# A change to a kernel

A Trainium2 kernel in raw Bass. Each change is traced through the code before it is run; then its result is given, and at the end why.

## The inputs

From the reference program:

~~~python
D_MODEL = 1024
BATCH = 1
SEQ = 256
DEPTH = 1
N_HEADS_DIL = 6
N_HEADS_MOBA = 6
N_HEADS_MEM = 4
N_HEADS_MIX = N_HEADS_DIL + N_HEADS_MOBA + N_HEADS_MEM
HEAD_DIM = D_MODEL // N_HEADS_MIX
W_DIL = N_HEADS_DIL * HEAD_DIM
W_MOBA = N_HEADS_MOBA * HEAD_DIM
W_MEM = N_HEADS_MEM * HEAD_DIM
MIX_WIDTH = W_DIL + W_MOBA + W_MEM
IN_WIDTH = 3 * W_DIL + 3 * W_MOBA + W_MEM
DIL_CONFIGS = ((128, 1), (512, 4), (2048, 16))
BAND_BLOCK = 128
MOBA_BLOCK = 256
MOBA_TOPK = 3
MOBA_QBLOCK = 128
MEM_LEN = 256
PEER_HEADS = 8
PEER_NKEYS = 128
PEER_EXPERTS = PEER_NKEYS * PEER_NKEYS
PEER_TOPK = 16
PEER_DKEY = 256
PEER_CHUNK = 128
RMS_EPS = 1e-6
NEG_INF = -1e30
DEPTH_2 = 2
RW_HEADS = 8
RW_HEAD = 64
RW_DIM = RW_HEADS * RW_HEAD
RW_LORA_W = 64
RW_LORA_A = 64
RW_LORA_G = 128
RW_SPLITS = [RW_DIM, 2 * RW_DIM, 3 * RW_DIM, 3 * RW_DIM + RW_LORA_W,
             3 * RW_DIM + RW_LORA_W + RW_LORA_A]
SG_GROUPS = 4
SG_CHUNK = 128
SG_GROUP_DIM = 128
AB_MIX_DIM = RW_DIM + SG_DIM
def setup_inputs(seed=0):
    out = dict(first_inputs(seed))
    for name, value in second_inputs(seed + 1).items():
        if name != "x":
            out[name + "_2"] = value
    return out
def setup_inputs(seed=0):
    import zlib
    import numpy as np
    out = dict(_drawn_inputs(seed))
    spreads = {}
    factors = {'qg_dil': 3.283,
     'kg_dil': 3.652,
     'qg_moba': 3.013,
     'kg_moba': 2.864,
     'qg_mem': 2.923,
     'kg_mem': 2.816,
     'og_dil': 2.992,
     'og_moba': 2.738,
     'og_mem': 3.03,
     'rw_w2_2': 5.317,
     'rw_a0_2': 3.235,
     'rw_k_k_2': 4.996,
     'rw_k_a_2': 4.716,
     'rw_gn_g_2': 8.0,
     'rw_gn_b_2': 8.0,
     'sg_ln_g_2': 8.0,
     'sg_ln_b_2': 8.0,
     'mla_q_norm_2': 8.0,
     'mla_kv_norm_2': 8.0,
     'moe_b_group_2': 4.831,
     'moe_b_expert_2': 8.0}
    for name, (base, spread) in spreads.items():
        noise = np.random.default_rng([zlib.crc32(name.encode()), seed]).standard_normal(out[name].shape)
        drawn = base * np.exp(spread * noise) if base else spread * noise
        out[name] = jnp.asarray(drawn.astype(out[name].dtype))
    for name, factor in factors.items():
        out[name] = (out[name] * factor).astype(out[name].dtype)
    return out
~~~

## The kernel

This version passes the check below. Parts that the changes do not touch are left out, as marked.

~~~python
from collections import deque
from contextlib import ExitStack, contextmanager
import math
import numpy as np
import concourse.bass as bass
from concourse import mybir
ALU = mybir.AluOpType
ACT = mybir.ActivationFunctionType
F32 = mybir.dt.float32
F32R = mybir.dt.float32r
U32 = mybir.dt.uint32
AX = mybir.AxisListType.X
P = 128
S = 256
NT = S // P
D = 1024
DC = D // P
# ... lines 18 to 24 left out
PH, PK, TOPK = 8, 128, 16
ROWS = PH * TOPK
# ... lines 27 to 29 left out
GROUP_SLOTS = TOPK
# ... lines 31 to 38 left out
NG, NPG = 4, 8
NE = NG * NPG
FF = 512
PAIRS = 2 * S
# ... lines 43 to 63 left out
    c["iota"] = np.tile(np.arange(PAIRS + P, dtype=np.float32), (P, 1))
# ... lines 65 to 70 left out
    group = np.arange(DC) // 3
# ... lines 72 to 74 left out
    rows, units = np.arange(2 * P // 16)[:, None, None], np.arange(16)[None, :, None]
# ... lines 76 to 97 left out
    at, parts, n = {}, [], 0
    for k, v in c.items():
        v = np.ascontiguousarray(v, dtype=np.float32)
        at[k] = (n, v.shape[1])
# ... lines 102 to 114 left out
    at, n = {}, 0
    for name, _, _, cols in vector_columns():
        at[name] = (n, cols)
# ... lines 118 to 120 left out
    def __init__(self, nc, name):
        self.sem = nc.alloc_semaphore(name=name)
        self.count = self.start = 0
    def up(self, n=1):
        self.count += n
        return self.sem
    def at(self, n):
        return self.start + n
# ... lines 129 to 131 left out
    def __init__(self, k, slots):
        self.k, self.slots = k, slots
        self.sources = []
        self.issued = self.free = 0
        self.rings = []
        self.next = deque((n, None) for n in range(slots))
        self.at, self.turn, self.places = {}, {}, {}
        self.used = [0] * MOST_SLOTS
        self.landed = [Signal(k.nc, f"weights_landed_{slots}_{i}") for i in range(MOST_SLOTS)]
    def add(self, aps):
        first = len(self.sources)
# ... lines 143 to 159 left out
    def view(self, n, kc, cols):
        return self.slot(n)[:, 0:kc * cols].rearrange("p (k n) -> p k n", k=kc)
    def load(self, sp):
        n = self.issued
        i, _ = self.next.popleft()
        self.next.append((i, n))
        self.at[n], self.places[n] = i, self.memory(i)
# ... lines 167 to 174 left out
    def wait_landed(self, pe, n):
        pe.wait_ge(self.landed[self.at[n]].sem, 16 * self.turn[n])
# ... lines 177 to 181 left out
    def prefetch(self, sp, end, first, freed, held=0, most=MOST_SLOTS, used=None):
        used = used or self.k.products
        self.free = end
        for _ in range(most * (end - first + 1)):
# ... lines 186 to 193 left out
    def refill(self, sp, most=MOST_SLOTS):
        for _ in range(most):
# ... lines 196 to 198 left out
class Kernel:
    def __init__(self, nc, dram, ctx):
        self.nc, self.dram, self.ctx, self.allocated = nc, dram, ctx, 0
# ... lines 202 to 205 left out
        self.products = signal("products")
        self.dve_evacuated = signal("dve_evacuated")
        self.act_evacuated = signal("act_evacuated")
        self.dve_step = signal("dve_step")
        self.act_step = signal("act_step")
        self.small_loaded = signal("small_loaded")
        self.x_landed = signal("x_landed")
        self.mem_landed = signal("mem_landed")
        self.masks_landed = signal("masks_landed")
# ... lines 215 to 227 left out
        self.places_ready = signal("places_ready")
        self.scores_ready = signal("scores_ready")
        self.scores_read = signal("scores_read")
        self.shift_ready = signal("shift_ready")
# ... lines 232 to 235 left out
        self.exps_ready = signal("exps_ready")
# ... lines 237 to 255 left out
        self.rows_indexed = signal("rows_indexed")
# ... lines 257 to 301 left out
        self.ps = ctx.enter_context(nc.psum_tensor("banks", [P, 8, 512], F32))
        self.streams = [WeightStream(self, n) for n in (FIRST_SLOTS, SLOTS)]
        self.stream = self.streams[0]
        self.const_at, _ = shape_constants()
# ... lines 306 to 310 left out
        self.slots_T = self.sb("slots_T", [P, 3, S])
# ... lines 312 to 314 left out
        self.stream.rings = [self.sb("weight_ring", [P, self.stream.slots, SLOT], ctx=self.ring_place)]
    def sb(self, name, shape, dt=F32, ctx=None):
        self.allocated += 1
        return (ctx or self.ctx).enter_context(self.nc.sbuf_tensor(f"{name}_{self.allocated}", shape, dt))
# ... lines 319 to 324 left out
    def const(self, name, rows=P):
        a, n = self.const_at[name]
        return self.dram["consts"][0:rows, a:a + n]
    def col(self, name, i, rows=P):
        a, _ = self.col_at[name]
        return self.cols_sb[0:rows, a + i:a + i + 1]
    def cols(self, name, rows=P):
        a, n = self.col_at[name]
        return self.cols_sb[0:rows, a:a + n]
    def v(self, ins):
        ins.then_inc(self.dve_step.up(), 1)
        self.nc.vector.wait_ge(self.dve_step.sem, self.dve_step.count)
# ... lines 337 to 353 left out
def run_products(k, units, tiles=(0, 0), beside=None, loads=(), most=MOST_SLOTS):
# ... lines 355 to 357 left out
    for tile, _, who, copies in units:
# ... lines 359 to 408 left out
def mm(k, out, lhsT, rhs, start=True, stop=True):
    return k.nc.tensor.matmul(out, lhsT, rhs, start=start, stop=stop)
def copy_out(k, out, rows, cols, scale=None, cols0=0, rows0=0):
# ... lines 412 to 421 left out
def token_products(k, xT, kc, tile, cols, c0, width, out, who=None, copy=None):
    units = []
    for tt in range(NT):
        def prod(ps, kk, tt=tt):
# ... lines 426 to 429 left out
        units.append((tile, [lambda ps, kk=kk, prod=prod: prod(ps, kk) for kk in range(kc)],
                      who or "va"[tt % 2], [cp]))
# ... lines 432 to 436 left out
class HighLow:
    PIECES = 4
    def __init__(self, k, tiles, x, c):
        self.k, self.tiles, self.x = k, tiles, x
        self.x_high, self.x_low = (k.sb(f"inputs_{n}", [P, DC, S], F32R, ctx=c)[:, :, :] for n in ("high", "low"))
        self.parts = [k.sb(f"weights_{n}", [P, self.PIECES, 2, 512], F32R, ctx=c) for n in ("high", "low")]
# ... lines 443 to 482 left out
def split_features(k, first, tiles, x, out, scale=None, loads=()):
# ... lines 484 to 539 left out
def norm_and_turn(k, x, gb, loads, products=None, hT=None, out=None, logits=None, eps=1e-5):
    nc = k.nc
    with ExitStack() as c:
# ... lines 543 to 546 left out
        if products:
            xT, first = products
            parts = HighLow(k, [first, first + 1], xT, c)
            done = {(0, 0): 4, (1, 0): 4, (0, 1): 5, (1, 1): 6}
        with k.stage() as block:
# ... lines 552 to 621 left out
            def _(dve):
                v = nc.vector
                def summed(tt, j):
                    if products:
                        dve.wait_ge(k.products.sem, k.products.at(done[tt, j]))
                        k.v(v.scalar_tensor_tensor(out=half_of(tt, j), in0=half_of(tt, j), scalar=ALPHA,
                                                   in1=k.ps[:, 2 * tt + j, :], op0=ALU.mult, op1=ALU.add))
                    v.bn_stats(st[:, tt, j, :], half_of(tt, j) if products else k.ps[:, 2 * tt + j, :]
                               ).then_inc(k.half_summed.up(), 1)
# ... lines 631 to 688 left out
def attention(k, heads, pairs_out, beside=lambda pool, h: None):
# ... lines 690 to 696 left out
    SCORES, DIAGS = LAG + 2, LAG
    with ExitStack() as c:
        sc = k.sb("scores", [P, SCORES, 2 * S], ctx=c)
# ... lines 700 to 705 left out
        with k.stage() as block:
# ... lines 707 to 710 left out
            def _(pe):
                def scores(i):
                    if i >= BANKS:
                        pe.wait_ge(k.exps_ready.sem, k.exps_ready.at(NT * (i - BANKS + 2)))
                    for tt in range(NT):
                        for n in range(len(heads[i][0])):
                            for h in (i, i + 1):
                                q, kt = heads[h][0][n], heads[h][1][n]
                                last = mm(k, score(h, tt), q[:, tt * P:(tt + 1) * P], kt[:, 0:width(h, tt)],
                                          n == 0, n == len(heads[i][0]) - 1)
                                if tt == NT - 1 and n == len(heads[i][0]) - 1:
                                    last.then_inc(k.scores_ready.up(), 1)
# ... lines 723 to 755 left out
            def _(dve):
                v = nc.vector
                def shifted(h):
# ... lines 759 to 826 left out
def first_projections(k, x, tiles, q_T, k_T, vs, masks, biases, groups):
    nc, sb = k.nc, k.sb
    UNITS, VALUES, BANKS, HEADS = 16, 6, 6, 16
    is_q = lambda u: u < 3 or 6 <= u < 9 or u in (12, 13)
    pair = lambda u: (u if u < 3 else u - 3 if u < 9 else u - 6 if u < 14 else u - 8)
# ... lines 832 to 854 left out
    products = {("unit", u): u + 1 for u in range(UNITS)}
# ... lines 856 to 859 left out
    with ExitStack() as c:
# ... lines 861 to 866 left out
        squares = sb("head_squares", [P, 3, S], ctx=c)
# ... lines 868 to 882 left out
        with k.stage() as block:
# ... lines 884 to 897 left out
            def _(pe):
# ... lines 899 to 912 left out
                def unit(u):
                    for turned, first in (("x_turn", 0), ("mem_turn", 14)):
                        if u == first:
                            pe.wait_ge(k.dve_evacuated.sem, k.dve_evacuated.at(served[turned, 3]))
                    src_high, src_low = xT if u < 14 else memT
                    ps = placed_at(("unit", u))
                    pe.wait_ge(k.weights_high.sem, k.weights_high.at(u + 1))
                    for ch in range(DC):
                        mm(k, ps[:, 0:S], part(w_high, u)[:, ch, :], src_high[:, ch, :], ch == 0, False)
                        mm(k, ps[:, 0:S], part(w_high, u)[:, ch, :], src_low[:, ch, :], False, False)
                    pe.wait_ge(k.weights_low.sem, k.weights_low.at(u + 1))
                    for ch in range(DC):
                        last = mm(k, ps[:, 0:S], part(w_low, u)[:, ch, :], src_high[:, ch, :], False, ch == DC - 1)
                    last.then_inc(k.products.up(), 1)
# ... lines 927 to 943 left out
                def summed(u):
                    pe.wait_ge(k.squares_ready.sem, k.squares_ready.at(u + 1))
                    mm(k, k.ps[0:HEADS, BANKS + u // 8, 0:S], sums_of[:, u % 8, :], squares[:, u % 3, :], u % 8 == 0,
                       u % 8 == 7).then_inc(k.sums_ready.up(), 1)
# ... lines 948 to 975 left out
            def _(dve):
# ... lines 977 to 986 left out
                    dve.wait_ge(k.act_evacuated.sem, k.act_evacuated.at(served[("unit", u)]))
# ... lines 988 to 1009 left out
                def weight_low(n):
                    dve.wait_ge(k.weights_high.sem, k.weights_high.at(n + 1))
                    v.tensor_tensor(part(w_low, n), raw(n), part(w_high, n), ALU.subtract).then_inc(k.weights_low.up(), 1)
                dve.wait_ge(k.small_loaded.sem, k.small_loaded.at(16 * 4))
# ... lines 1014 to 1051 left out
            def _(act):
# ... lines 1053 to 1062 left out
                def unit(u):
                    act.wait_ge(k.products.sem, k.products.at(products[("unit", u)]))
                    nc.scalar.activation(dst(u), bank(("unit", u))[:, 0:S], ACT.Copy).then_inc(k.act_evacuated.up(), 1)
                def values(n):
                    _, _, width, c0 = value[n // 2]
                    act.wait_ge(k.products.sem, k.products.at(products[("value", n)]))
                    nc.scalar.activation(vs[:, n % 2, c0:c0 + width], bank(("value", n))[:, 0:width],
                                         ACT.Copy).then_inc(k.act_evacuated.up(), 1)
                def turned_high(item):
                    dve_turns = item[1] + 1 + (4 if item[0] == "mem_turn" else 0)
                    act.wait_ge(k.rows_turned.sem, k.rows_turned.at(dve_turns))
                    for j in range(2):
                        src, gain_, high, _ = turned_of(item, j)
                        nc.scalar.activation(high, src, ACT.Copy, scale=gain_).then_inc(k.inputs_high.up(), 1)
                def weight_high(n):
# ... lines 1078 to 1083 left out
                    nc.scalar.activation(part(w_high, n), raw(n), ACT.Copy).then_inc(k.weights_high.up(), 1)
# ... lines 1085 to 1096 left out
                act.wait_ge(k.shift_ready.sem, k.shift_ready.at(1))
# ... lines 1098 to 1105 left out
                act.wait_ge(k.shift_ready.sem, k.shift_ready.at(2))
# ... lines 1107 to 1110 left out
                act.wait_ge(k.shift_ready.sem, k.shift_ready.at(3))
# ... lines 1112 to 1122 left out
                act.wait_ge(k.shift_ready.sem, k.shift_ready.at(4))
# ... lines 1124 to 1127 left out
                values(3)
                weight_high(27)
# ... lines 1130 to 1136 stand in the diff
        q_T = sb("queries_T", [P, H_MIX // 2, S], ctx=c)
        k_T = sb("keys_T", [P, H_MIX // 2, S], ctx=c)
        masks = sb("attention_constants", [P, 3, P + S], ctx=c)
        biases = sb("dilated_biases", [P, H_DIL, P + S], ctx=c)
        groups = sb("mixed_groups", [P, 3 * (DC + P)], ctx=c)
        group_norm = sb("mixed_group_norms", [3, S], ctx=c)
        first_projections(k, x, tiles, q_T, k_T, vs, masks, biases, groups)
        mixed = sb("mixed_T", [P, DC, S], ctx=c)
        squares = sb("mixed_squares_T", [P, DC, S], ctx=c)
# ... lines 1146 to 1155 left out
        def squared(pool, h):
            if h >= 7 and h % 2 or h == H_MIX - 1:
                for p in range((h - 7) // 2, H_MIX // 2 if h == H_MIX - 1 else (h - 5) // 2):
                    pool.wait_ge(k.heads_taken.sem, k.heads_taken.at(p + 1))
# ... lines 1160 to 1167 stand in the diff
        rows_of = groups[0:3, 3 * DC:].rearrange("p (g n) -> p g n", g=3)
# ... lines 1169 to 1178 stand in the diff
                def projected(tt, j):
                    if tt == 0:
                        k.stream.wait_landed(pe, first + j)
                    w = k.stream.view(first + j, DC, 512)
# ... lines 1183 to 1196 left out
                for ch in range(DC):
                    last = mm(k, k.ps[0:3, 4, 0:S], of_group[:, ch, :], squares[:, ch, :], ch == 0, ch == DC - 1)
                last.then_inc(k.sums_ready.up(), 1)
                pe.wait_ge(k.norms_ready.sem, k.norms_ready.at(1))
                for g in range(3):
                    mm(k, k.ps[:, 5 + g, 0:S], rows_of[:, g, :], group_norm[:, :]).then_inc(k.norms_spread.up(), 1)
                projected(0, 0)
# ... lines 1204 to 1209 stand in the diff
            def _(dve):
                v = nc.vector
                def summed(tt, j):
                    dve.wait_ge(k.products.sem, k.products.at(2 * tt + j + 1))
                    v.tensor_tensor(half_of(tt, j), half_of(tt, j), k.ps[:, 2 * tt + j, :],
                                    ALU.add).then_inc(k.half_summed.up(), 1)
                def scaled(tt):
                    dve.wait_ge(k.row_sums.sem, k.row_sums.at(2 * (tt + 1)))
                    k.v(v.tensor_tensor(f[:, tt, 0:1], f[:, tt, 0:1], f[:, tt, 1:2], ALU.add))
                    v.tensor_scalar(f[:, tt, 0:1], f[:, tt, 0:1], 1.0 / D, 1e-6, ALU.mult,
                                    ALU.add).then_inc(k.shift_ready.up(), 1)
# ... lines 1221 to 1223 left out
                def taken(tt, j):
                    dve.wait_ge(k.rows_turned.sem, k.rows_turned.at(2 * tt + j + 1))
                    gains = k.cols("g_ffn")[:, 4 * j:4 * j + 4].unsqueeze(2).to_broadcast([P, 4, P])
                    v.tensor_tensor(hT[:, 4 * j:4 * j + 4, tt * P:(tt + 1) * P],
                                    k.ps[:, 4 + 2 * tt + j, :].rearrange("p (c n) -> p c n", c=4), gains,
                                    ALU.mult).then_inc(k.dve_evacuated.up(), 1)
                dve.wait_ge(k.sums_ready.sem, k.sums_ready.at(1))
                v.tensor_scalar(group_norm[:, :], k.ps[0:3, 4, 0:S], 1e-6, None, ALU.add).then_inc(k.shift_ready.up(), 1)
                dve.wait_ge(k.norms_rooted.sem, k.norms_rooted.at(1))
                v.reciprocal(group_norm[:, :], group_norm[:, :]).then_inc(k.norms_ready.up(), 1)
                for ch in range(DC):
                    dve.wait_ge(k.norms_spread.sem, k.norms_spread.at(1 + ch // 3))
                    v.scalar_tensor_tensor(out=mixed[:, ch, :], in0=mixed[:, ch, :], scalar=k.col("og_dil", ch),
                                           in1=k.ps[:, 5 + ch // 3, 0:S], op0=ALU.mult,
                                           op1=ALU.mult).then_inc(k.norms_applied.up(), 1)
                summed(0, 0)
                summed(0, 1)
                scaled(0)
# ... lines 1242 to 1248 stand in the diff
            @block.scalar
            def _(act):
                act.wait_ge(k.shift_ready.sem, k.shift_ready.at(1))
# ... lines 1252 to 1257 stand in the diff
                        nc.scalar.activation(square[:, j, :], half_of(tt, j), ACT.Square,
                                             accum_out=f[:, tt, j:j + 1]).then_inc(k.row_sums.up(), 1)
                    act.wait_ge(k.shift_ready.sem, k.shift_ready.at(tt + 2))
                    nc.scalar.activation(f[:, tt, 0:1], f[:, tt, 0:1], ACT.Sqrt).then_inc(k.norms_rooted.up(), 1)
def top16(k, lists, between):
    v = k.nc.vector
    steps = [lambda a, b, t, i: v.max(t[:, 0:8], a),
             lambda a, b, t, i: v.max_index(i[:, 0:8], t[:, 0:8], a),
             lambda a, b, t, i: v.match_replace(b, t[:, 0:8], a, -3e38),
             lambda a, b, t, i: v.max(t[:, 8:16], b),
             lambda a, b, t, i: v.max_index(i[:, 8:16], t[:, 8:16], b)]
    for n, step in enumerate(steps):
        for item in lists:
            step(*item).then_inc(k.dve_step.up(), 1)
# ... lines 1272 to 1277 stand in the diff
    def __init__(self, k, c, index, slots):
        self.k, self.index, self.slots = k, index, slots
        self.pick = k.sb("token_of_half", [P, HALF_P], ctx=c)
        self.h = k.sb("h_rows", [P, NT, D], ctx=c)
        self.rows = [k.sb(f"{n}_rows", [P, m, D], ctx=c) for n, m in zip("uv", BUFFERS_OF)]
        self.dots = k.sb("row_dots", [P, ROW_BUFFERS], ctx=c)
        self.squashed = k.sb("row_dots_squashed", [P, ROW_BUFFERS], ctx=c)
        self.gate = k.sb("row_gates", [P, ROW_BUFFERS, HALF_P], ctx=c)
    @staticmethod
    def place(j):
        group, n = divmod(j, GROUP_SLOTS)
        return group % NT, group // NT * GROUP_SLOTS + n
    def landed(self, eng, which, j):
        turn, b = divmod(j, BUFFERS_OF[which])
        eng.wait_ge(self.k.row_landed[which][b], 16 * (turn + 1))
    def gather(self, pool, which, j):
        k, b, (tt, slot) = self.k, j % BUFFERS_OF[which], self.place(j)
        pool.indirect_dma_start(self.rows[which][:, b, :], None, k.dram[("peer_u_rows", "peer_v_rows")[which]],
                                bass.IndirectOffsetOnAxis(ap=self.index[:, tt, slot:slot + 1], axis=0)
                                ).then_inc(k.row_landed[which][b], 16)
# ... lines 1298 to 1313 stand in the diff
    def dot(self, dve, j):
# ... lines 1315 to 1330 left out
        k, b, (tt, slot) = self.k, j % ROW_BUFFERS, self.place(j)
# ... lines 1332 to 1337 left out
    def add(self, pe, j):
        k, b, (tt, slot) = self.k, j % ROW_BUFFERS, self.place(j)
        self.landed(pe, 1, j)
        pe.wait_ge(k.row_gates_ready.sem, k.row_gates_ready.at(j + 1))
        top, low = slice(0, HALF_P), slice(HALF_P, P)
        for tokens, half, places in ((top, 0, top), (low, 0, low), (top, 1, low), (low, 1, top)):
            last = k.nc.tensor.matmul(k.ps[places, 2 * tt + half, :], self.gate[tokens, b, :],
# ... lines 1345 to 1351 stand in the diff
        memT = sb("memory_2_T", [P, DC, S], ctx=c)
        sub = sb("sub_keys_T", [P, 2, PH, PK], ctx=c)
        qT = sb("peer_queries_T", [P, 2, 2, S], ctx=c)
        sc = sb("sub_scores", [P, PH, NT, 2, PK], ctx=c)
        k.stream.more_slots(sb("one_more_first_slot", [P, 1, SLOT], ctx=c))
        units = []
        for h in range(PH):
            for side in range(2):
                units.append(feature_products(k, hT, DC, tiles["w_peer_q"] + h // 2, 512, (2 * (h % 2) + side) * P, P,
                                              [(qT[:, h % 2, side, :], 0, P)], "a"))
# ... lines 1362 to 1365 left out
            units.append((None, prods, "a", [copy_out(k, sc[:, h, :, :, :].rearrange("p t s n -> p (t s n)"), P, 512)]))
        kv = [(sb("xa_k_T", [P, DC, S], ctx=c), sb("xa_v", [P, NT, D], ctx=c)) for _ in range(2)]
        for layer, (k_T, v_rows) in enumerate(kv):
            t0 = tiles["xa_kv"] + 4 * layer
            for j in range(2):
                for m in range(4):
                    units.append(feature_products(k, memT, DC, t0 + j, 512, m * P, P, [(k_T[:, 4 * j + m, :], 0, P)], "a"))
# ... lines 1373 to 1432 stand in the diff
            sp.dma_start(iota[:, :], k.const("iota")[:, 0:TOPK]).then_inc(k.small_loaded.up(16), 16)
            sp.dma_start(memT[:, :, :], k.dram["mem_2_T"]).then_inc(k.small_loaded.up(16), 16)
        def store_kv(sp):
            for layer, (k_T, v_rows) in enumerate(kv):
                sp.wait_ge(k.act_evacuated.sem, k.act_evacuated.at(24 + 12 * (layer + 1)))
# ... lines 1438 to 1451 stand in the diff
        @block.sync
        def _(sp):
            loads(sp)
            k.stream.prefetch(sp, tiles[1], tiles[0], freed, len(units))
            store_kv(sp)
# ... lines 1457 to 1468 left out
        def _(dve):
            done = 0
            def step(limit=g.COUNT):
                nonlocal done
                if done + g.AHEAD < limit or limit == g.COUNT:
                    g.dot(dve, done + g.AHEAD)
                    g.weigh(dve, done)
# ... lines 1476 to 1493 stand in the diff
                step()
        @block.tensor
        def _(pe):
            seen = set()
            def unit(n):
                tile, products, _, _ = units[n]
                if tile is None:
                    pe.wait_ge(k.act_evacuated.sem, k.act_evacuated.at(n))
                elif n >= 4:
                    pe.wait_ge(k.act_evacuated.sem, k.act_evacuated.at(n - 3))
                if tile is not None and tile not in seen:
                    k.stream.wait_landed(pe, tile)
                    seen.add(tile)
# ... lines 1507 to 1522 stand in the diff
                                       (k.ps[0:HALF_P, 2 * tt + 1, :], k.ident[:, HALF_P:], 1),
# ... lines 1524 to 1531 stand in the diff
                    unit(beside[j])
                g.add(pe, j)
        @block.scalar
        def _(act):
            def evacuate(n):
# ... lines 1537 to 1556 stand in the diff
def first_block(k, tiles):
    nc, sb = k.nc, k.sb
# ... lines 1559 to 1566 stand in the diff
def store(k, pairs, wait=True):
    with k.stage() as block:
# ... lines 1569 to 1575 left out
    nc, sb = k.nc, k.sb
# ... lines 1577 to 1589 left out
def rw_shape(k, shapes, name, rows=P):
# ... lines 1591 to 1594 left out
def rwkv_front(k, tiles, hT, cat_T, scratch, AR, rows, decay_end, bonus_v, gates_T, gained_T, shapes, early, late):
    nc, sb = k.nc, k.sb
# ... lines 1597 to 1600 left out
    with ExitStack() as c:
# ... lines 1602 to 1621 left out
        squares = Kt[:, :, :].rearrange("p m (g n) -> p (m g) n", n=P)
# ... lines 1623 to 1630 left out
        place = lambda t, m: t[:, :] if t is lows or t is sgl else t[:, m, :]
        tile_of = lambda u: t0 + (u // 2 if u < 4 else 2 if u < 6 else 3 + (u - 6) // 4)
        freed = {t0: 2, t0 + 1: 4, t0 + 2: 6, t0 + 3: 10, t0 + 4: 14, t0 + 5: 18}
        with k.stage() as block:
# ... lines 1635 to 1638 left out
            def _(pool):
# ... lines 1640 to 1642 left out
                pool.wait_ge(k.small_loaded.sem, k.small_loaded.at(LOADS))
# ... lines 1644 to 1647 left out
            def _(pe):
                def unit(u):
                    t = tile_of(u)
                    if u in (0, 2, 4, 6, 10, 14):
                        k.stream.wait_landed(pe, t)
                    if 6 <= u < 10:
                        pe.wait_ge(k.unit_scaled.sem, k.unit_scaled.at(u - 5))
                    elif u >= 10:
                        pe.wait_ge(k.unit_shifted.sem, k.unit_shifted.at(u - 9))
                    ps = k.ps[:, u % 6, :]
                    if u < 4:
                        w = k.stream.view(t, DC, 512)
                        for kk_ in range(DC):
                            last = mm(k, ps, hT[:, kk_, (u % 2) * P:(u % 2 + 1) * P], w[:, kk_, :], kk_ == 0, kk_ == DC - 1)
                    else:
                        cols, c0 = (256, (u - 4) * P) if u < 6 else (512, (u - 6) % 4 * P)
                        w = k.stream.view(t, DC, cols)
                        for kk_ in range(DC):
                            last = mm(k, ps[:, 0:S], w[:, kk_, c0:c0 + P], hT[:, kk_, :], kk_ == 0, kk_ == DC - 1)
                    last.then_inc(k.products.up(), 1)
# ... lines 1668 to 1674 left out
                def lora(which, b, emptied, n):
                    pe.wait_ge(k.small_loaded.sem, k.small_loaded.at(LOADS))
# ... lines 1677 to 1884 left out
            def _(dve):
                v = nc.vector
                def shifted(u):
# ... lines 1888 to 1976 left out
    nc, sb = k.nc, k.sb
# ... lines 1978 to 2177 left out
def mla_heads(k, hT, t0, ones, trig, swap, mask, q_T, k_T, v):
# ... lines 2179 to 2182 left out
    unit = {name: u for u, name in enumerate(names)}
# ... lines 2184 to 2188 left out
    with ExitStack() as c:
        low = k.sb("mla_low_T", [P, 4, S], ctx=c)
        key = k.sb("mla_key_rope_T", [P, S], ctx=c)
        squares = k.sb("mla_squares", [P, 4, S], ctx=c)
# ... lines 2193 to 2197 left out
        with k.stage() as block:
# ... lines 2199 to 2203 left out
            def _(pe):
# ... lines 2205 to 2220 left out
                def summed(i):
                    ps = begin(f"sum{i}")
                    pe.wait_ge(k.squares_ready.sem, k.squares_ready.at(2 * i + 2))
                    for n in range(2):
                        last = mm(k, ps[:, 0:S], ones, squares[:, 2 * i + n, :], n == 0, n == 1)
                    last.then_inc(k.products.up(), 1)
# ... lines 2227 to 2368 left out
    sb = k.sb
# ... lines 2370 to 2384 left out
    nc, sb = k.nc, k.sb
# ... lines 2386 to 2399 left out
def moe(k, x, layer, tiles, router, logits, hT, gb, loads, ninth, late_slot, hT_out, out):
    nc, sb = k.nc, k.sb
    first = tiles[f"moe{layer}"]
# ... lines 2403 to 2646 left out
    def __init__(self, k, c):
        self.window = k.sb("window_rows_T", [P, 2, DC, W], ctx=c)
        self.silu = k.sb("silu_out", [P, 2, HALF], ctx=c)
        self.hid = k.sb("expert_hidden", [P, 2, HALF], ctx=c)
        self.hid_T = k.sb("expert_hidden_T", [P, 2, 2, P], ctx=c)
        self.outs = k.sb("expert_outputs", [P, 2, 512], ctx=c)
        self.share = k.sb("gate_of_window_row", [P, 2, S], ctx=c)
        self.part = k.sb("gate_parts", [P, 2, S], ctx=c)
UP_BANK, DOWN_BANK, TURN_BANK = 4, 6, 7
def up_products(k, ps, window, flat):
    for ch in range(DC):
# ... lines 2658 to 2662 left out
        last = k.nc.tensor.transpose(ps[:, m * P:(m + 1) * P], hidden_chunk(hid, m), k.ident)
# ... lines 2664 to 2671 left out
    for tt in range(NT):
# ... lines 2673 to 2679 left out
    landed, rows_in, gate, up, silu_in, gated, turned, copied, down, evacuated, parted, shared, combined = (
        nc.alloc_semaphore(name=f"late_{n}_{layer}") for n in
        ("landed", "rows_in", "gate", "up", "silu_in", "gated", "turned", "copied", "down", "evacuated", "parted",
         "shared", "combined"))
# ... lines 2684 to 2888 left out
    nc, sb = k.nc, k.sb
    x = k.x
    with ExitStack() as c:
        spare = sb("gain_bias_h_T", [P, 6 * D], ctx=c)
        gb = spare[:, 0:2 * D].rearrange("p (a n) -> p a n", a=2)
        hT = spare[:, 2 * D:4 * D].rearrange("p (c n) -> p c n", c=DC)
# ... lines 2895 to 2938 left out
        st, tiles = k.stream, {}
# ... lines 2940 to 2943 left out
        tiles["w_out"] = st.add(columns(wt("w_out")))
        tiles["w_peer_q"] = st.add(columns(wt("w_peer_q")))
        for layer in range(2):
            tiles.setdefault("xa_kv", st.add(columns(wt("xa_wkv_2", layer))))
# ... lines 2948 to 2983 left out
    for name, src, rows, n in vector_columns():
# ... lines 2985 to 2994 left out
    dram = {n: nc.dram_tensor(f"in_{n}", a.shape, F32, kind="ExternalInput").ap() for n, a in arrays.items()}
    for n, shape in (("xa_k_T", [2, P, DC, S]), ("xa_v", [2, P, NT, D])):
        dram[n] = nc.dram_tensor(n, shape, F32, kind="Internal").ap()
# ... lines 2998 to 3002 left out
~~~

## The check

Each version is built for the chip and then run in the instruction-level simulator with its race detector on. The run must end, and the outputs must be finite and agree with the reference within bounds. A version can fail by a data race, a semaphore race, a deadlock, NaN or inf, wrong values, a read of memory that it has not written, or a refusal by the build. The simulator fills memory that was never written with NaN and refuses most reads of bytes that still belong to an earlier tile. The race detector takes semaphore waits and drains, with what follows from them, as order. Queue order serves between TensorE's matmuls and transposes, except in the row-tile case below; on another engine it does not order a compute instruction's write after an earlier compute instruction's read, whatever the distance. It also counts as data races, when nothing orders them, two engines on one PSUM bank and 32-partition quadrant, reads included; two matmuls from different row tiles of one tiling mode into one bank and quadrant; and two Pool instructions in which different Q7 cores both read or both write the same 16 partitions, the cores being counted from each operand's start partition. A wait on an engine's compute instruction covers its earlier compute instructions. Most reads of SBUF or PSUM bytes last written under another tensor's name are refused, padding included.

## Change 1, to the kernel above

~~~diff
--- before.py
+++ after.py
@@ -1130,7 +1130,7 @@
                 values(4)
                 values(5)
                 act.wait_ge(k.groups_landed.sem, k.groups_landed.at(16))
-def first_block_attention(k, x, tiles, hT):
+def first_block_attention(k, x, tiles, hT, row_index):
     nc, sb = k.nc, k.sb
     with ExitStack() as c:
         vs = sb("values", [P, NT, HD * H_MIX], ctx=c)
@@ -1160,8 +1160,8 @@
                     nc.gpsimd.tensor_tensor(squares[:, p, :], mixed[:, p, :], mixed[:, p, :],
                                             ALU.mult).then_inc(k.group_squares.up(), 1)
         attention(k, heads, lambda p: mixed[:, p, :], squared)
-        mixed_out(k, x, mixed, squares, groups, group_norm, tiles["w_out"], hT)
-def mixed_out(k, x, mixed, squares, groups, group_norm, first, hT):
+        mixed_out(k, x, mixed, squares, groups, group_norm, tiles["w_out"], hT, row_index)
+def mixed_out(k, x, mixed, squares, groups, group_norm, first, hT, row_index):
     nc = k.nc
     with ExitStack() as c:
         of_group = groups[:, 0:3 * DC].rearrange("p (c g) -> p c g", g=3)
@@ -1169,10 +1169,12 @@
         f = k.sb("x_factors", [P, NT, 2], ctx=c)
         diag = k.sb("x_diagonals", [P, NT, P], ctx=c)
         square = k.sb("x_squares", [P, 2, 512], ctx=c)
+        group = FirstGroup(k, c, first + 2, hT, row_index)
         half_of = lambda tt, j: x[:, tt, j * 512:(j + 1) * 512]
         with k.stage() as block:
             @block.sync
             def _(sp):
+                group.loads(sp)
                 k.stream.prefetch(sp, first + 2, first, {first: 3, first + 1: 4})
             @block.tensor
             def _(pe):
@@ -1204,6 +1206,8 @@
                 projected(0, 1)
                 projected(1, 0)
                 turned(0)
+                group.products(pe)
+                group.score_products(pe)
                 projected(1, 1)
                 turned(1)
             @block.vector
@@ -1242,7 +1246,13 @@
                 summed(1, 0)
                 taken(0, 0)
                 taken(0, 1)
-                summed(1, 1)
+                hooks = 0
+                def between():
+                    nonlocal hooks
+                    hooks += 1
+                    if hooks == 5:
+                        summed(1, 1)
+                group.route(dve, between)
                 scaled(1)
                 taken(1, 0)
                 taken(1, 1)
@@ -1252,6 +1262,8 @@
                 nc.scalar.activation(group_norm[:, :], group_norm[:, :], ACT.Sqrt).then_inc(k.norms_rooted.up(), 1)
                 for tt in range(NT):
                     for j in range(2):
+                        if tt and j:
+                            group.evacuate(act)
                         act.wait_ge(k.half_summed.sem, k.half_summed.at(2 * tt + j + 1))
                         if tt:
                             act.wait_ge(k.row_sums.sem, k.row_sums.at(2 * tt + j - 1))
@@ -1272,6 +1284,106 @@
         if n % 2:
             between()
         v.wait_ge(k.dve_step.sem, k.dve_step.count)
+class KeyRouting:
+    def __init__(self, k, c, iota, row_index, scores):
+        self.k, self.iota, self.row_index, self.scores = k, iota, row_index, scores
+        self.best = k.sb("best_keys", [P, 2, TOPK], ctx=c)
+        self.place = k.sb("best_places", [P, 2, TOPK], U32, ctx=c)
+        self.placef = k.sb("best_places_float", [P, 2, TOPK], ctx=c)
+        self.pair = k.sb("pair_sums", [P, TOPK * TOPK], ctx=c)
+        self.spare = k.sb("spare", [P, 2, TOPK * TOPK], ctx=c)
+        self.ps_top = k.sb("pair_best", [P, TOPK], ctx=c)
+        self.ps_at = k.sb("pair_places", [P, TOPK], U32, ctx=c)
+        self.digit = k.sb("pair_digits", [P, 2, TOPK], U32, ctx=c)
+        self.digitf = k.sb("pair_digits_float", [P, 2, TOPK], ctx=c)
+        self.tot = k.sb("gate_sums", [P, 1], ctx=c)
+        self.rows = k.slots_T[:, :, :].rearrange("p n (t j) -> p t n j", t=NT)
+    @staticmethod
+    def slots(group):
+        h, tt = divmod(group, NT)
+        return h, tt, slice(h * TOPK, (h + 1) * TOPK)
+    def route(self, dve, group, between, scored, shifted):
+        k, v, rows = self.k, self.k.nc.vector, self.rows
+        best, place, placef, pair, spare, ps_top, ps_at, digit, digitf = (
+            self.best, self.place, self.placef, self.pair, self.spare, self.ps_top, self.ps_at, self.digit, self.digitf)
+        hots = [P, TOPK, TOPK]
+        h, tt, of = self.slots(group)
+        dve.wait_ge(k.act_evacuated.sem, k.act_evacuated.at(scored))
+        top16(k, [(self.scores(h, tt, s), spare[:, s, 0:PK], best[:, s, :], place[:, s, :]) for s in range(2)], between)
+        k.v(v.tensor_copy(placef[:, :, :], place[:, :, :]))
+        k.v(v.tensor_tensor(pair[:, :].rearrange("p (a b) -> p a b", a=TOPK),
+                            best[:, 0, :].unsqueeze(2).to_broadcast(hots), best[:, 1, :].unsqueeze(1).to_broadcast(hots),
+                            ALU.add))
+        top16(k, [(pair[:, :], spare[:, 0, :], ps_top[:, :], ps_at[:, :])], between)
+        k.v(v.tensor_scalar(digit[:, 0, :], ps_at[:, :], 4, None, ALU.logical_shift_right))
+        k.v(v.tensor_scalar(digit[:, 1, :], ps_at[:, :], TOPK - 1, None, ALU.bitwise_and))
+        k.v(v.tensor_copy(digitf[:, :, :], digit[:, :, :]))
+        between()
+        for s in range(2):
+            hot = spare[:, s, :].rearrange("p (j a) -> p j a", a=TOPK)
+            k.v(v.tensor_tensor(hot, digitf[:, s, :].unsqueeze(2).to_broadcast(hots),
+                                self.iota.unsqueeze(1).to_broadcast(hots), ALU.is_equal))
+            k.v(v.tensor_tensor(hot, hot, placef[:, s, :].unsqueeze(1).to_broadcast(hots), ALU.mult))
+            k.v(v.tensor_reduce(rows[:, tt, s, of], hot, AX, ALU.add))
+            between()
+        v.scalar_tensor_tensor(self.row_index[:, tt, of], rows[:, tt, 0, of], float(PK), rows[:, tt, 1, of], ALU.mult,
+                               ALU.add).then_inc(k.rows_indexed.up(), 1)
+        v.tensor_tensor(rows[:, tt, 2, of], ps_top[:, :], ps_top[:, 0:1].to_broadcast([P, TOPK]),
+                        ALU.subtract).then_inc(shifted.up(), 1)
+    def normalise(self, dve, group):
+        k, v, tot = self.k, self.k.nc.vector, self.tot
+        _, tt, of = self.slots(group)
+        dve.wait_ge(k.exps_ready.sem, k.exps_ready.at(group + 1))
+        e = self.rows[:, tt, 2, of]
+        k.v(v.tensor_reduce(tot[:, :], e, AX, ALU.add))
+        k.v(v.reciprocal(tot[:, :], tot[:, :]))
+        k.v(v.tensor_scalar(e, e, tot[:, :], None, ALU.mult))
+    def exponentials(self, act, group):
+        k = self.k
+        _, tt, of = self.slots(group)
+        if group:
+            act.wait_ge(k.shift_ready.sem, k.shift_ready.at(group))
+        k.nc.scalar.activation(self.rows[:, tt, 2, of], self.rows[:, tt, 2, of], ACT.Exp).then_inc(k.exps_ready.up(), 1)
+class FirstGroup:
+    def __init__(self, k, c, tile, hT, row_index):
+        self.k, self.tile, self.hT = k, tile, hT
+        self.sub = k.sb("first_sub_keys_T", [P, 2, PK], ctx=c)
+        self.q = k.sb("first_queries_T", [P, 2, P], ctx=c)
+        self.sc = k.sb("first_scores", [P, 2, PK], ctx=c)
+        self.iota = k.sb("first_iota_16", [P, TOPK], ctx=c)
+        self.routing = KeyRouting(k, c, self.iota[:, :], row_index, lambda h, tt, side: self.sc[:, side, :])
+    def loads(self, sp):
+        k = self.k
+        for n in range(2):
+            sp.dma_start(self.sub[:, n, :], k.dram[f"subkeys_T_{n + 1}"][:, 0, :]).then_inc(k.masks_landed.up(16), 16)
+        sp.dma_start(self.iota[:, :], k.const("iota")[:, 0:TOPK]).then_inc(k.small_loaded.up(16), 16)
+    def products(self, pe):
+        k = self.k
+        k.stream.wait_landed(pe, self.tile)
+        w = k.stream.view(self.tile, DC, 512)
+        pe.wait_ge(k.dve_evacuated.sem, k.dve_evacuated.at(2))
+        for side in range(2):
+            for ch in range(DC):
+                last = mm(k, k.ps[:, 4, side * P:(side + 1) * P], w[:, ch, side * P:(side + 1) * P], self.hT[:, ch, 0:P],
+                          ch == 0, ch == DC - 1)
+        last.then_inc(k.places_ready.up(), 1)
+    def score_products(self, pe):
+        k = self.k
+        pe.wait_ge(k.masks_landed.sem, k.masks_landed.at(32))
+        pe.wait_ge(k.act_evacuated.sem, k.act_evacuated.at(1))
+        for side in range(2):
+            last = mm(k, k.ps[:, 5, side * PK:(side + 1) * PK], self.q[:, side, :], self.sub[:, side, :])
+        last.then_inc(k.places_ready.up(), 1)
+    def evacuate(self, act):
+        k = self.k
+        for n, out in enumerate((self.q, self.sc)):
+            act.wait_ge(k.places_ready.sem, k.places_ready.at(n + 1))
+            k.nc.scalar.activation(out[:, :, :].rearrange("p s n -> p (s n)"), k.ps[:, 4 + n, 0:2 * P],
+                                   ACT.Copy).then_inc(k.act_evacuated.up(), 1)
+    def route(self, dve, between):
+        k = self.k
+        dve.wait_ge(k.small_loaded.sem, k.small_loaded.at(16))
+        self.routing.route(dve, 0, between, 2, k.dve_evacuated)
 class GatheredRows:
     AHEAD = 1
     COUNT = NT * ROWS
@@ -1298,16 +1410,16 @@
     def gather_u(self, pool, j):
         k = self.k
         if j < self.COUNT:
-            if j % GROUP_SLOTS == 0:
-                pool.wait_ge(k.rows_indexed.sem, k.rows_indexed.at(j // GROUP_SLOTS + 1))
+            if j and j % GROUP_SLOTS == 0:
+                pool.wait_ge(k.rows_indexed.sem, k.rows_indexed.at(j // GROUP_SLOTS))
             if j >= ROW_BUFFERS:
                 pool.wait_ge(k.u_rows_used.sem, k.u_rows_used.at(j - ROW_BUFFERS + 1))
             self.gather(pool, 0, j)
     def gather_v(self, pool, j):
         k = self.k
         if j < self.COUNT:
-            if j % GROUP_SLOTS == 0:
-                pool.wait_ge(k.rows_indexed.sem, k.rows_indexed.at(j // GROUP_SLOTS + 1))
+            if j and j % GROUP_SLOTS == 0:
+                pool.wait_ge(k.rows_indexed.sem, k.rows_indexed.at(j // GROUP_SLOTS))
             if j >= BUFFERS_OF[1]:
                 pool.wait_ge(k.v_rows_used.sem, k.v_rows_used.at(j - BUFFERS_OF[1] + 1))
             self.gather(pool, 1, j)
@@ -1345,7 +1457,7 @@
                                       self.rows[1][tokens, j % BUFFERS_OF[1], half * 512:(half + 1) * 512],
                                       start=False, stop=slot == ROWS - 1, skip_group_check=True)
         last.then_inc(k.v_rows_used.up(), 1)
-def peer(k, x, hT, tiles):
+def peer(k, x, hT, tiles, row_index):
     nc, sb = k.nc, k.sb
     with ExitStack() as c:
         iota = sb("iota_16", [P, TOPK], ctx=c)
@@ -1373,60 +1485,8 @@
             for j in range(2):
                 units += token_products(k, memT, DC, t0 + 2 + j, 512, 0, 512,
                                         lambda tt, j=j, v_rows=v_rows: v_rows[:, tt, 512 * j:512 * (j + 1)], "a")
-        hots = [P, TOPK, TOPK]
-        best = sb("best_keys", [P, 2, TOPK], ctx=c)
-        place = sb("best_places", [P, 2, TOPK], U32, ctx=c)
-        placef = sb("best_places_float", [P, 2, TOPK], ctx=c)
-        pair = sb("pair_sums", [P, TOPK * TOPK], ctx=c)
-        spare = sb("spare", [P, 2, TOPK * TOPK], ctx=c)
-        ps_top = sb("pair_best", [P, TOPK], ctx=c)
-        ps_at = sb("pair_places", [P, TOPK], U32, ctx=c)
-        digit = sb("pair_digits", [P, 2, TOPK], U32, ctx=c)
-        digitf = sb("pair_digits_float", [P, 2, TOPK], ctx=c)
-        rows = k.slots_T[:, :, :].rearrange("p n (t j) -> p t n j", t=NT)
-        tot = sb("gate_sums", [P, 1], ctx=c)
-        row_index = sb("row_index", [P, NT, ROWS], U32, ctx=c)
-        gathered = GatheredRows(k, c, row_index, rows)
-        def slots(group):
-            h, tt = divmod(group, NT)
-            return h, tt, slice(h * TOPK, (h + 1) * TOPK)
-        def route(dve, group, between):
-            v = nc.vector
-            h, tt, of = slots(group)
-            dve.wait_ge(k.act_evacuated.sem, k.act_evacuated.at(3 * h + 3))
-            top16(k, [(sc[:, h, tt, s, :], spare[:, s, 0:PK], best[:, s, :], place[:, s, :]) for s in range(2)], between)
-            k.v(v.tensor_copy(placef[:, :, :], place[:, :, :]))
-            k.v(v.tensor_tensor(pair[:, :].rearrange("p (a b) -> p a b", a=TOPK),
-                                best[:, 0, :].unsqueeze(2).to_broadcast(hots), best[:, 1, :].unsqueeze(1).to_broadcast(hots),
-                                ALU.add))
-            top16(k, [(pair[:, :], spare[:, 0, :], ps_top[:, :], ps_at[:, :])], between)
-            k.v(v.tensor_scalar(digit[:, 0, :], ps_at[:, :], 4, None, ALU.logical_shift_right))
-            k.v(v.tensor_scalar(digit[:, 1, :], ps_at[:, :], TOPK - 1, None, ALU.bitwise_and))
-            k.v(v.tensor_copy(digitf[:, :, :], digit[:, :, :]))
-            between()
-            for s in range(2):
-                hot = spare[:, s, :].rearrange("p (j a) -> p j a", a=TOPK)
-                k.v(v.tensor_tensor(hot, digitf[:, s, :].unsqueeze(2).to_broadcast(hots),
-                                    iota[:, :].unsqueeze(1).to_broadcast(hots), ALU.is_equal))
-                k.v(v.tensor_tensor(hot, hot, placef[:, s, :].unsqueeze(1).to_broadcast(hots), ALU.mult))
-                k.v(v.tensor_reduce(rows[:, tt, s, of], hot, AX, ALU.add))
-                between()
-            v.scalar_tensor_tensor(row_index[:, tt, of], rows[:, tt, 0, of], float(PK), rows[:, tt, 1, of], ALU.mult,
-                                   ALU.add).then_inc(k.rows_indexed.up(), 1)
-            v.tensor_tensor(rows[:, tt, 2, of], ps_top[:, :], ps_top[:, 0:1].to_broadcast([P, TOPK]),
-                            ALU.subtract).then_inc(k.shift_ready.up(), 1)
-        def normalise(dve, group):
-            v = nc.vector
-            _, tt, of = slots(group)
-            dve.wait_ge(k.exps_ready.sem, k.exps_ready.at(group + 1))
-            e = rows[:, tt, 2, of]
-            k.v(v.tensor_reduce(tot[:, :], e, AX, ALU.add))
-            k.v(v.reciprocal(tot[:, :], tot[:, :]))
-            k.v(v.tensor_scalar(e, e, tot[:, :], None, ALU.mult))
-        def exponentials(act, group):
-            _, tt, of = slots(group)
-            act.wait_ge(k.shift_ready.sem, k.shift_ready.at(group + 1))
-            nc.scalar.activation(rows[:, tt, 2, of], rows[:, tt, 2, of], ACT.Exp).then_inc(k.exps_ready.up(), 1)
+        gathered = GatheredRows(k, c, row_index, k.slots_T[:, :, :].rearrange("p n (t j) -> p t n j", t=NT))
+        routing = KeyRouting(k, c, iota[:, :], row_index, lambda h, tt, side: sc[:, h, tt, side, :])
         def loads(sp):
             for n in range(2):
                 sp.dma_start(sub[:, n, :, :], k.dram[f"subkeys_T_{n + 1}"]).then_inc(k.masks_landed.up(16), 16)
@@ -1438,14 +1498,14 @@
                 sp.dma_start(k.dram["xa_k_T"][layer], k_T[:, :, :]).then_inc(k.rows_stored.up(16), 16)
                 sp.dma_start(k.dram["xa_v"][layer], v_rows[:, :, :]).then_inc(k.rows_stored.up(16), 16)
             sp.wait_ge(k.rows_stored.sem, k.rows_stored.at(64))
-        gather_and_route(k, x, hT, gathered, units, (tiles["w_peer_q"], tiles["xa_kv"] + 8), loads, route, normalise,
-                         exponentials, store_kv)
-def gather_and_route(k, x, hT, g, units, tiles, loads, route, normalise, exponentials, store_kv):
+        gather_and_route(k, x, hT, gathered, units, (tiles["w_peer_q"], tiles["xa_kv"] + 8), loads, routing, store_kv)
+def gather_and_route(k, x, hT, g, units, tiles, loads, routing, store_kv):
     nc = k.nc
-    EARLY, EVERY = 6, 5
+    EARLY, EVERY, SOON = 3, 5, (3, 6, 9)
     groups = g.COUNT // GROUP_SLOTS
     freed = {unit[0]: n + 1 for n, unit in enumerate(units)}
-    beside = {EVERY * (n + 1): EARLY + n for n in range(len(units) - EARLY)}
+    beside = {j: EARLY + n for n, j in enumerate(SOON)}
+    beside |= {SOON[-1] + EVERY * (n + 1): EARLY + len(SOON) + n for n in range(len(units) - EARLY - len(SOON))}
     assert max(beside) < g.COUNT - EVERY
     routed = {}
     with k.stage() as block:
@@ -1476,18 +1536,17 @@
                     done += 1
             nc.vector.tensor_tensor(g.pick[:, :], k.ident[:, 0:HALF_P], k.ident[:, HALF_P:],
                                     ALU.add).then_inc(k.dve_step.up(), 1)
+            routing.normalise(dve, 0)
             dve.wait_ge(k.small_loaded.sem, k.small_loaded.at(32))
-            route(dve, 0, lambda: None)
-            normalise(dve, 0)
             dve.wait_ge(k.rows_copied.sem, k.rows_copied.at(4))
             for j in range(g.AHEAD):
                 g.dot(dve, j)
             for group in range(1, groups):
-                route(dve, group, lambda: step(group * GROUP_SLOTS))
+                routing.route(dve, group, lambda: step(group * GROUP_SLOTS), 3 * (group // NT) + 3, k.shift_ready)
                 routed[done + g.AHEAD] = group
                 for _ in range(3):
                     step(group * GROUP_SLOTS)
-                normalise(dve, group)
+                routing.normalise(dve, group)
                 while done < group * GROUP_SLOTS:
                     step()
             while done < g.COUNT:
@@ -1507,16 +1566,12 @@
                 for product in products:
                     last = product(k.ps[:, 4 + n % 4, :])
                 last.then_inc(k.products.up(), 1)
-            for n in range(2):
-                unit(n)
-            pe.wait_ge(k.masks_landed.sem, k.masks_landed.at(32))
-            unit(2)
             for tt in range(NT):
                 for ch in range(DC):
                     last = nc.tensor.transpose(k.ps[:, 2 * tt + ch // 4, ch % 4 * P:(ch % 4 + 1) * P],
                                                hT[:, ch, tt * P:(tt + 1) * P], k.ident)
                 last.then_inc(k.rows_turned.up(), 1)
-            unit(3)
+            unit(0)
             pe.wait_ge(k.rows_copied.sem, k.rows_copied.at(4))
             for tt in range(NT):
                 for out, tokens, j in ((k.ps[:, 2 * tt, :], k.ident, 0),
@@ -1524,8 +1579,9 @@
                                        (k.ps[HALF_P:, 2 * tt + 1, :], k.ident[:, 0:HALF_P], 1)):
                     nc.tensor.matmul(out, tokens, x[:, tt, j * 512:(j + 1) * 512],
                                      start=True, stop=False, skip_group_check=True)
-            for n in range(4, EARLY):
-                unit(n)
+            unit(1)
+            pe.wait_ge(k.masks_landed.sem, k.masks_landed.at(32))
+            unit(2)
             pe.wait_ge(k.small_loaded.sem, k.small_loaded.at(32))
             for j in range(g.COUNT):
                 if j in beside:
@@ -1537,20 +1593,17 @@
                 act.wait_ge(k.products.sem, k.products.at(n + 1))
                 for copy in units[n][3]:
                     copy(nc.scalar, k.ps[:, 4 + n % 4, :]).then_inc(k.act_evacuated.up(), 1)
-            for n in range(3):
-                evacuate(n)
+            routing.exponentials(act, 0)
             for tt in range(NT):
                 act.wait_ge(k.rows_turned.sem, k.rows_turned.at(tt + 1))
                 for j in range(2):
                     nc.scalar.activation(g.h[:, tt, j * 512:(j + 1) * 512], k.ps[:, 2 * tt + j, :],
                                          ACT.Copy).then_inc(k.rows_copied.up(), 1)
-            evacuate(3)
-            exponentials(act, 0)
-            for n in range(4, EARLY):
+            for n in range(EARLY):
                 evacuate(n)
             for j in range(g.COUNT):
                 if j in routed:
-                    exponentials(act, routed[j])
+                    routing.exponentials(act, routed[j])
                 g.squash(act, j)
                 if j - g.AHEAD - 1 in beside:
                     evacuate(beside[j - g.AHEAD - 1])
@@ -1559,8 +1612,9 @@
     x = k.x
     with ExitStack() as c:
         hT = sb("peer_input_T", [P, DC, S], ctx=c)
-        first_block_attention(k, x, tiles, hT)
-        peer(k, x, hT, tiles)
+        row_index = sb("row_index", [P, NT, ROWS], U32, ctx=c)
+        first_block_attention(k, x, tiles, hT, row_index)
+        peer(k, x, hT, tiles, row_index)
     k.ring_place.close()
     k.stream = k.streams[1]
     k.place_ring()
~~~

### Trace

1. Hunks in order.
- `first_block_attention` and `mixed_out` take `row_index`. `mixed_out` builds `FirstGroup` (about 8 KiB of SBUF) with tile `first + 2`.
- SP gains three loads, on `masks_landed` and `small_loaded`.
- PE gains `group.products` (bank 4) and `group.score_products` (bank 5), both before `projected(1, 1)`.
- DVE routes group 0, with `summed(1, 1)` called from hook 5.
- ACT gains `group.evacuate` at tt=1, j=1.
- `KeyRouting` carries the old closures. Its `exponentials` waits `shift_ready.at(group)`, and only when group is not 0.
- `gather_u` and `gather_v` wait `rows_indexed.at(j // 16)`, with none for j=0.
- `peer` drops the routing of group 0. EARLY becomes 3, SOON is (3, 6, 9), and the PE/ACT prologue is reordered.
- `first_block` allocates `row_index`, 1 KiB.

2. New PSUM accesses in `mixed_out`. Bank 4 held the group sums and then the `turned(0)` output; bank 5 held a norm spread and then `turned(0)`. Is either still being read? `taken(0, 0)` and `taken(0, 1)` are the last DVE readers and raise `dve_evacuated` to 2. `group.products` waits `dve_evacuated.at(2)`, so both banks are free for PE, and `hT[:, 0:8, 0:128]` is complete. ACT reads bank 4 after `places_ready` 1. PE writes bank 5 only after `act_evacuated` 1, which also covers `q`. ACT reads bank 5 after `places_ready` 2, while PE goes on to bank 3 and then 6 and 7. DVE reads bank 3 in `summed(1, 1)` after `products` 4. No two engines meet in a bank.

3. Accumulation bits. Sides 0 and 1 share bank 4, and side 1's start clears the bank's bits. Side 0 has finished all eight chunks by then. The Trainium skill's PSUM page says that only bits are cleared, not data, so side 0's values stay. In bank 5 each side is a single matmul, with the same result.

4. Values. Unit h=0 used weight columns `(2 * (h % 2) + side) * P`, that is 0 and 128; the new code uses `side * P`. The output is [key dim, token], which serves as lhsT against `sub[:, side, :]`, head 0 of `subkeys_T`. The result is [token, key]. `sc[:, side, :]` is [P,128], matching `spare[:, s, 0:PK]`. Tile: w_out is 1024 columns in two tiles of 512, so `first + 2` is `w_peer_q`, added next.

5. Can the landed wait on `first + 2` deadlock? With s ring slots this tile replaces tile `first + 2 - s`. At s=2 that is `first`, freed at product 3, `projected(1, 0)`, which PE issues earlier; a larger s needs only older tiles. The interior of `prefetch` is left out, but its freed map shows nothing waiting on product 4 ahead of that load. SP is traced before PE, so `self.at[n]` exists. The tile is retained until `peer` releases it through its own `freed`.

6. Cycle check in `mixed_out`.
- DVE: summed(0,0), summed(0,1), scaled(0), summed(1,0), taken(0,0), taken(0,1), then route waits `act_evacuated` 2.
- ACT reaches tt=1, j=1 after `half_summed` 3, then evacuates twice on `places_ready` 1 and 2.
- PE reaches those after `turned(0)`, needing `dve_evacuated` 2 and `act_evacuated` 1.

Nothing here needs `projected(1, 1)`. Hooks: each `top16` has n=0..4 and calls at n=1 and 3, giving 1, 2, then 3, 4; the call after the digits is 5; the sides give 6 and 7. `summed(1, 1)` therefore runs exactly once, and PE runs `projected(1, 1)` after the score products without needing DVE's route. ACT then gets `half_summed` 4 and makes `row_sums` 4, which `scaled(1)` awaits. The chain closes without a cycle.

7. Do the borrowed counters disturb existing waits? The printed ACT waits are `shift_ready` 1, 2 and 3 for the norm and the two scales. Route passes `k.dve_evacuated` as `shifted`, making that semaphore 3 after the route; the only printed waiter there asks for 2. `masks_landed.at(32)` is the full sum of two DMAs, and `small_loaded.at(16)` is one. The skill's DMA page says only the full count means the data has landed, and both waits are full. Whether left-out lines use `places_ready` in this stage is not visible.

8. DVE ordering inside the route. Each dependent instruction follows `k.v` or the `top16` wait. `summed(1, 1)` lands between two completed steps, touching x and bank 3 only. The last two instructions read completed rows and `ps_top`, and nothing later in the stage touches their outputs.

9. Handoff to `peer`. `row_index` and `slots_T` keep their names across both stages. `gather(0)` and `exponentials(act, 0)` have no semaphore; they rest on the stage boundary. Its code is left out, but `hT` from `taken(1, 1)` crosses it likewise. Counts are stage-relative through `at`. Group 1 gives the first `rows_indexed` and the first `shift_ready`; j=16 waits 1, j=255 waits 15, and there are 15 routes. `exps_ready` still counts group 0, so `group + 1` is right. The pick's increment is covered by the first `k.v` of `normalise`.

10. `peer` prologue. PE: transposes, unit 0 (bank 4), `rows_copied` 4, seeds in banks 0 to 3, unit 1 (bank 5), masks, unit 2 (bank 6, waiting evacuated 2). ACT: exponentials, four copies, evacuate 0, 1, 2. DVE: normalise 0, dot 0, route(1) waiting evacuated 3. All reachable. Unit 3 uses bank 7, first use in this stage. Unit 4 waits evacuated 1 for bank 4.

11. Scores deadline. There are 24 + 24 = 48 units. `beside` is 3:3, 6:4, 9:5, 14:6, ..., the last 9 + 210 = 219, below 251. ACT evacuates at j+2. Route(2) waits 6, so unit 5 must be evacuated at ACT j=11, needing dot 11. Before route(2) the drain loop has done=16 with dots to 16, so it is met. In general, unit 3h+2 is evacuated at 15h-4 against dots to 32h-16: h=1 gives 11 against 16, h=7 gives 101 against 208. PE at j=9 runs unit 5 after evacuated 5, made at ACT j=8. For group 1, route ends with done=7, routed[8]=1; three steps bring dots to 10, and ACT reaches j=8 needing only evacuate(3) at j=5, whose unit follows add(2).

12. `qT` reuse: unit 6 overwrites `qT[:, 0, 0]`, last read by unit 2. ACT waits `products` 7, later than unit 2's. `store_kv` still waits 36 and 48, the same totals as one evacuation per unit.

13. Space. `mixed_out` adds about 8 KiB after the attention scratch is closed; projections and attention carry 1 KiB more. The totals cannot be formed from printed lines.

14. Weighing: no fault found. The riskiest new access is PE writing bank 4 and then bank 5, closed by `pe.wait_ge(k.dve_evacuated.sem, k.dve_evacuated.at(2))`, followed by the `act_evacuated.at(1)` wait. What remains is unseen space and unseen signal use. The forecast is that the version passes.

Verdict before the run: it passes the check (chance of passing: 87 in 100).

### Result

The version passed the check.

## Why change 1 passed

A near version deadlocked:

~~~text
DeadlockException: Deadlock detected!
simulate(): machine quiescent with 52 timeline(s) still parked — deadlock:
  core 0 I-1692: parked on SemWait { wait: SyncWait { sync_type: semaphore, id: 100, ant_name: Some("products"), wait_mode: sem_ge_imm, wait_value: Some(32), wait_reg: None }, receive_overhead_ns: 0 }
  core 0 I-1770: parked on SemWait { wait: SyncWait { sync_type: semaphore, id: 102, ant_name: Some("act_evacuated"), wait_mode: sem_ge_imm, wait_value: Some(23), wait_reg: None }, receive_overhead_ns: 29 }
[cut]
~~~

From that version to this one:

~~~diff
--- before.py
+++ after.py
@@ -1263,4 +1263,6 @@
                 for tt in range(NT):
                     for j in range(2):
+                        if tt and j:
+                            group.evacuate(act)
                         act.wait_ge(k.half_summed.sem, k.half_summed.at(2 * tt + j + 1))
                         if tt:
~~~

The weak point is the three-engine handshake for group 0 in `mixed_out`. PE's `score_products` waits `k.act_evacuated.at(1)`. DVE's route waits `act_evacuated.at(2)` before its first `top16`. Both increments come only from ACT's `group.evacuate(act)`.

The call must also stand before `act.wait_ge(k.half_summed.sem, ...)` at tt=1, j=1. The fourth `half_summed` comes from `summed(1, 1)`, which runs at hook 5 inside the route, after that wait. At its place ACT needs only `places_ready` 1 and 2, which PE makes before `projected(1, 1)`.

The near version lacks the call. I-1770 is parked on `act_evacuated` 23. `first_projections` makes 16 unit and 6 value evacuations, 22 in all, so 23 fits `at(1)`: likely PE in `score_products`. PE then never reaches `projected(1, 1)`. I-1692 on `products` 32 is likely SP's prefetch waiting for the fourth product, from `{first: 3, first + 1: 4}`. The start value 28 that this implies is not printed, and other parked waits are cut off.

The deciding rule comes from the code and is borne out by the message: a `wait_ge` needs an increment that does not itself depend on that wait.

The trace in hindsight. Step 6 decided it: it ordered ACT's evacuation before the fourth `half_summed` and found `summed(1, 1)` at hook 5 exactly once.

Two statements are false. Step 9 says that j=255 waits 15, but `gather_u` and `gather_v` wait only where `j % GROUP_SLOTS == 0`, so the last wait, for 15, is at j=240, and j=255 follows it without a wait on `rows_indexed`; the conclusion holds. Steps 1 and 13 say "about 8 KiB". The new tensors of `FirstGroup` and its `KeyRouting` total 6980 bytes per partition, about 6.8 KiB.

Step 5 rested on the left-out body of `prefetch`. Step 7 rested on left-out uses of `places_ready`, step 9 on the left-out stage boundary, and step 13 on unprinted space totals. The pass settles these doubts for the build and simulator; a chip run was not run. The unit counts and deadlines of step 11 recount correctly.

To carry over. When work is moved into a stage where one engine's wait sits inside another's routine, check that the evacuation feeding that routine is issued before the evacuating engine's own wait on the routine's later output.
